# A change to a kernel

A Trainium2 kernel in raw Bass. Each change is traced through the code before it is run; then its result is given, and at the end why.

## The inputs

From the reference program:

~~~python
D_MODEL = 1024
BATCH = 1
SEQ = 256
DEPTH = 1
N_MEM = 256
EPS = 1e-6
GLA_HEADS = 4
GLA_DK = D_MODEL // 16
GLA_DV = D_MODEL // 8
GLA_RANK = 16
GLA_GATE_NORMALIZER = 16.0
GLA_CHUNK = 64
MOBA_HEADS = 4
MOBA_DH = D_MODEL // 16
MOBA_BLOCK = 256
MOBA_TOPK = 3
MOBA_QBLOCK = 128
MEM_HEADS = 4
MEM_DH = D_MODEL // 16
GLA_QK_W = GLA_HEADS * GLA_DK
GLA_V_W = GLA_HEADS * GLA_DV
MOBA_W = MOBA_HEADS * MOBA_DH
MEM_W = MEM_HEADS * MEM_DH
D_MIX = GLA_V_W + MOBA_W + MEM_W
IN_SPLITS = (GLA_QK_W, GLA_QK_W, GLA_V_W, GLA_V_W, GLA_RANK, MOBA_W, MOBA_W, MOBA_W, MEM_W)
D_IN = sum(IN_SPLITS)
N_GROUPS = 4
EXPERTS_PER_GROUP = 8
N_EXPERTS = N_GROUPS * EXPERTS_PER_GROUP
MOE_TOPK = 2
MOE_FF = D_MODEL // 2
MOE_BLOCK = 128
DEPTH_2 = 2
HEAD_DIM = 64
N_EVEN = (DEPTH_2 + 1) // 2
N_ODD = DEPTH_2 // 2
A_HEADS = D_MODEL // (4 * HEAD_DIM)
B_HEADS = D_MODEL // (2 * HEAD_DIM)
IDX_HEADS = 8
IDX_DIM = 64
TOPK_MAX = 256
C_HEADS = D_MODEL // HEAD_DIM
C_KV_HEADS = C_HEADS // 4
def setup_inputs(seed=0):
    out = dict(first_inputs(seed))
    for name, value in second_inputs(seed + 1).items():
        if name != "x":
            out[name + "_2"] = value
    return out
def setup_inputs(seed=0):
    import zlib
    import numpy as np
    out = dict(_drawn_inputs(seed))
    spreads = {}
    factors = {'mem_norm_g': 8.0,
     'gla_out_norm_g': 3.13,
     'moba_q_norm_g': 6.432,
     'moba_k_norm_g': 5.605,
     'mem_q_norm_g': 8.0,
     'mem_k_norm_g': 8.0,
     'b_router_group': 8.0,
     'b_router_expert': 3.456,
     'norm_mix_2': 3.986,
     'norm_ffn_2': 7.991,
     'qn_a_2': 8.0,
     'kn_a_2': 8.0,
     'lam_q1_2': 4.741,
     'lam_k1_2': 4.222,
     'lam_q2_2': 8.0,
     'lam_k2_2': 8.0,
     'subln_a_2': 35.774,
     'qn_b_2': 8.0,
     'kn_b_2': 8.0,
     'qn_c_2': 44.858,
     'kn_c_2': 50.283,
     'sinks_c_2': 64.0}
    for name, (base, spread) in spreads.items():
        noise = np.random.default_rng([zlib.crc32(name.encode()), seed]).standard_normal(out[name].shape)
        drawn = base * np.exp(spread * noise) if base else spread * noise
        out[name] = jnp.asarray(drawn.astype(out[name].dtype))
    for name, factor in factors.items():
        out[name] = (out[name] * factor).astype(out[name].dtype)
    return out
~~~

## The kernel

This version passes the check below. Parts that the changes do not touch are left out, as marked.

~~~python
import numpy as np
import concourse.bass as bass
from concourse import mybir
from contextlib import ExitStack
FP = mybir.dt.float32
FR = mybir.dt.float32r
I32 = mybir.dt.int32
U32 = mybir.dt.uint32
ALU = mybir.AluOpType
ACT = mybir.ActivationFunctionType
AXX = mybir.AxisListType.X
NEG = -1.0e30
EPS = 1e-6
# ... lines 14 to 20 stand in the diff
    def __call__(self, op, *args, up=None, **kw):
        if self.last:
            self.e.wait_ge(*self.last)
        sem = up or self.own
        op(*args, **kw).then_inc(sem, 1)
        self.n[sem.name] = self.n.get(sem.name, 0) + 1
        self.last = (sem, self.n[sem.name])
class Count:
    def __init__(self):
        self.n = {}
    def next(self, sem, by=1):
        self.n[sem.name] = self.n.get(sem.name, 0) + by
        return sem, self.n[sem.name]
    def now(self, sem):
        return sem, self.n[sem.name]
class Side:
# ... lines 37 to 47 left out
    def end(self):
# ... lines 49 to 54 left out
    def __init__(self, begin, side, use=None, lag=2):
        self.begin, self.side, self.use, self.lag, self.fed, self.then = begin, side, use, lag, [], {}
        self.begun = set()
    def ahead(self, i):
        self.begin(i)
        self.begun.add(i)
# ... lines 61 to 77 left out
    def product(self, i0, n, then):
        self.then[i0 + n - 1] = then
        for i in range(i0, i0 + n):
            self(i)
# ... lines 82 to 88 left out
        self.loads, self.ada_order, self.rows = [], [], {}
        self.chunks, self.first = [], {}
# ... lines 91 to 95 left out
    def feed(self, load, q):
        self.chunks.append((load, q))
# ... lines 98 to 106 left out
    def product(self, name, n, part=None):
        k = self.load("w", name)
        self.first[name] = len(self.chunks)
        for q in range(n):
            self.feed(k, q)
    def out_loads(self, j):
        self.moe["wo", j] = [self.load("w", ("wo", j, u)) for u in range(2)]
    def out_proj(self, j):
        self.first["wo", j] = len(self.chunks)
        for k in self.moe["wo", j]:
            for q in range(4):
                self.feed(k, q)
# ... lines 119 to 184 left out
    p.end = len(p.chunks)
    return p
def build(nc, A, out_ap, dbg):
    ctx = ExitStack()
    with ctx:
        part = [ctx]
        def sb(name, shape, dt=FP):
            return part[0].enter_context(nc.sbuf_tensor(name, shape, dt))
        def both(name, shape):
            with nc.sbuf_tensor(name + "_r", shape, FR) as rounded:
                pass
            return sb(name, shape), rounded
# ... lines 197 to 200 left out
        def sem(name):
            return ctx.enter_context(nc.semaphore(name))
        ring, ringR = both("ring", [128, NR, 4096])
# ... lines 204 to 210 stand in the diff
        gmask = sb("gmask", [128, 128])
        strict = sb("strict", [128, 128])
        negd = sb("negd", [128, 256])
        negw = sb("negw", [128, 256])
# ... lines 215 to 229 stand in the diff
        iot = sb("iot", [128, 32])
# ... lines 231 to 233 left out
        rt = sb("rt", [128, 2, 36])
# ... lines 235 to 238 left out
        wt = sb("wt", [128, 2, 32])
        M = sb("M", [128, 2, 32])
        rk = sb("rk", [128, 2, 32])
        m1 = sb("m1", [128, 32])
# ... lines 243 to 248 stand in the diff
        _, WF = both("W_a", [128, 3072])
        XF = [z[:, 1024 * i:1024 * i + 1024] for z in (WF, XXr) for i in range(3)]
# ... lines 251 to 260 stand in the diff
        scope()
        _, WFc = both("W_c", [128, 3072])
        XXc, XXcr = both("X_c", [128, 3084])
        XFc = [z[:, 1024 * i:1024 * i + 1024] for z in (WFc, XXcr) for i in range(3)]
        RRc, RFc = both("R_c", [128, 13312])
        R1c, R2c = RRc[:, 0:8192], RRc[:, 8192:13312]
        ps = [ctx.enter_context(nc.psum_tensor(f"ps{i}", [128, 512], FP)) for i in range(8)]
# ... lines 268 to 271 left out
        s_w = [sem(f"s_w{i}") for i in range(NR + MR)]
        s_part = [sem(f"s_part{i}") for i in range(4)]
# ... lines 274 to 279 stand in the diff
        s_xd, s_f = sem("s_x_added"), sem("s_feature")
# ... lines 281 to 290 left out
        s_gla = sem("s_gla")
        s_sc, s_mx, s_ex, s_nm, s_tr, s_cp, s_pv, s_oh, s_fin = [sem("s_attn_" + n) for n in (
            "scores", "max", "exp", "normed", "turned", "copied", "values", "out_hi", "out")]
# ... lines 294 to 301 stand in the diff
        s_sw, s_tg, s_sT, s_sx, s_xs = [sem("s_scatter_" + n) for n in ("slots", "turned", "sT", "product", "added")]
# ... lines 303 to 312 left out
        m0, m1_ = plan.experts[0], plan.experts[-1]
        order, slot, before = list(range(NR)), [], {}
# ... lines 315 to 321 stand in the diff
            order.append(z)
            slot.append(z)
# ... lines 324 to 332 stand in the diff
            freed[k] = (s_use, i + 1)
# ... lines 334 to 336 left out
            freed[k] = (s_mm, m + 1)
# ... lines 338 to 343 stand in the diff
        beside = {first["wo", j] + c for j in range(3) for c in range(2)}
        buf, last_use, previous = [], {}, []
        for i in range(nch):
# ... lines 347 to 350 left out
            previous.append(last_use.get(b))
# ... lines 352 to 358 stand in the diff
            return (cut(ring[:, slot[k], 1024 * q:1024 * q + 1024]), cut(ringR[:, slot[k], 1024 * q:1024 * q + 1024]),
                    cut(XF[buf[i]]))
# ... lines 361 to 377 left out
        blocks, later, rows_first = [], [], []
# ... lines 379 to 390 left out
        g_attn = rows_of(8, r128(A["attn_norm_g"][0]))[0]
        g_mem = rows_of(8, r128(A["mem_norm_g"][0]))[0]
# ... lines 393 to 413 left out
        g_ffn = gf8[:, :]
# ... lines 415 to 424 left out
        all_small = (s_ld1, 16 * len(later))
        two = lambda z, n: z.rearrange("p (a n) -> p a n", a=n)
        hL_a = RF[:, 11264:13312].rearrange("p (c n) -> p c n", c=8)
        hL_ma = RF[:, 8192:10240].rearrange("p (c n) -> p c n", c=8)
        memv = two(R1[:, 6144:8192], 2)
        mH = RF[:, 4096:6144].rearrange("p (c n) -> p c n", c=8)
        mL = hnF[:, :, :].rearrange("p a n -> p (a n)").rearrange("p (c n) -> p c n", c=8)
        gqT, gkT = two(R2[:, 0:512], 2), two(R2[:, 512:1024], 2)
        gv, gr, mqk, mvq = [two(R1[:, 1024 * i:1024 * i + 1024], 2) for i in range(4)]
        mkv, gl, gt = two(R1[:, 6144:7168], 2), two(R1[:, 7168:7680], 2), two(R1[:, 7680:8192], 2)
# ... lines 435 to 460 left out
        A8 = st[:, 96:104]
        xo = hn
# ... lines 463 to 468 stand in the diff
        row_gate = lambda l, i: l == 1 and i // 2 == 5
# ... lines 470 to 504 left out
        t1 = Attn(XX, hL_ma, [
# ... lines 506 to 515 left out
        t3 = Attn(XXc, hL_m, [
# ... lines 517 to 526 left out
        eg, pg, ex2, w2 = [two(st[:, a:b], 2) for a, b in ((64, 72), (72, 76), (76, 80), (80, 84))]
# ... lines 528 to 531 left out
        def sync(sp):
            def load(k):
# ... lines 534 to 541 stand in the diff
                    w = dst.rearrange("p (m c n) -> p m c n", m=2, c=8)
                    for m, name in enumerate(("ffn_gate_2", "ffn_up_2")):
                        sp.dma_start(w[:, m], nat(A[name][l], 0, 8, 256 * u, 256 * u + 256)).then_inc(s_w[slot[k]], 16)
                    return
                if what[0] == "ada":
                    _, l, i = what
                    src = nat(A["ada_w_2"][l], 0, 8, 512 * i, 512 * i + 512)
                elif what[0] == "moe":
                    _, name, g, q = what
                    w = A[name][0, 4 * g:4 * g + 4]
                    if whole(g, name):
                        rows_each = 4 if name == "w_down" else 8
                        src = w[q].rearrange("(p c) n -> p c n", c=rows_each)
                        dst = dst.rearrange("p (c n) -> p c n", c=rows_each)
                    elif name == "w_down":
                        src = w.rearrange("e (p c) n -> p e c n", c=4)[:, :, q, :]
                        dst = dst.rearrange("p (e n) -> p e n", e=4)
                    else:
                        src = w.rearrange("e (p c) n -> p e c n", c=8)[:, :, 2 * q:2 * q + 2, :]
                        dst = dst.rearrange("p (e c n) -> p e c n", e=4, c=2)
                    sp.dma_start(dst, src).then_inc(s_w[slot[k]], 16)
                    return
# ... lines 564 to 570 stand in the diff
                sp.dma_start(dst, src).then_inc(s_w[slot[k]], 16)
            for row, ap in rows_first:
                sp.dma_start(row, ap).then_inc(s_rows0, 16)
            for i in range(2):
                sp.dma_start(x[:, i, :], A["x"][0, 128 * i:128 * i + 128]).then_inc(s_x, 16)
            last_moe = plan.experts[-1]
            for k in range(last_moe + 2):
                load(k)
                if k == 1:
                    sp.dma_start(memv, A["mem"][0].rearrange("(a p) d -> p a d", p=128)).then_inc(s_mem, 16)
                if k == NR - 2:
                    for dst, ap in later:
                        sp.dma_start(dst, ap).then_inc(s_ld1, 16)
            sp.wait_ge(s_flag, 1)
            v = sp.value_load(flag[0:1, 0:1], min_val=0, max_val=256)
            with sp.If(v > NS):
                sp.wait_ge(s_sx, NX)
                for e in range(NX):
                    if e:
                        sp.wait_ge(s_op, 4 * e)
# ... lines 591 to 593 left out
                    if e:
                        sp.wait_ge(s_opd, e)
                    sp.dma_start(more[:, 2, :].rearrange("p (c n) -> p c n", c=4),
                                 A["w_down"][0, e].rearrange("(c p) n -> p c n", p=128)).then_inc(s_o[2], 16)
                sp.wait_ge(s_opd, NX)
            for k in range(last_moe + 2, nload):
                load(k)
            for a in range(2):
                for d in range(2):
                    sp.wait_ge(s_xd, 29 + 2 * a + d)
# ... lines 604 to 668 left out
        def scalar(act):
            S = Chain(act, s_act)
            C = Count()
            side, ev = Side(), set()
            steps = lambda n: iter(range(n))
            act_op = act.activation
            two4 = lambda z: z.rearrange("p (j n) -> p j n", j=4)
            def copy(out, in_, scale=1.0, up=None):
                S(act_op, out, in_, ACT.Copy, scale=scale, up=up)
# ... lines 678 to 686 left out
            def begin(i, XF):
                w, wl, wh = chunk(i, 1, XF)
                act.wait_ge(*arrived(i))
                if previous[i] is not None:
                    act.wait_ge(s_use, previous[i] + 1)
                copy(wh, w, up=s_hi)
                ada(("f", i))
            def evacuate(dst, bs, i):
                act.wait_ge(s_use, i + 1)
                for a in range(2):
                    copy(dst[:, a, :], ps[bs[a]][:, 0:dst.shape[2]], up=s_ev)
            def norm(dst, src, ss, ready, junk=None):
                for a in range(2):
                    for sem_, n in ready[a]:
                        act.wait_ge(sem_, n)
# ... lines 702 to 711 stand in the diff
                    if s_hred.name in C.n:
                        act.wait_ge(*C.now(s_hred))
# ... lines 714 to 719 left out
            def attend(n, beside, chunks=(), XF=None):
                at_n = attns[n]
                def ahead(u):
                    k = u - len(at_n.units) + len(chunks)
                    if k >= 0:
                        begin(chunks[k], XF)
# ... lines 726 to 749 left out
            def out_proj(j, tb, XF, attended):
                if j < 2:
                    act.wait_ge(s_gc, j + 1)
                    for c in range(4):
                        act.wait_ge(s_tp, tb + c + 1)
                        copy(hH[:, c, :], ps[4 + c][:, 0:256], scale=gc, up=s_tH)
                act.wait_ge(s_fin, attended)
                for c in range(2, 8):
                    begin(first["wo", j] + c, XF)
# ... lines 759 to 771 left out
            act.dma_start(wlr[:, :, :], A["w_in"][0][:, 1536:1552].rearrange("(c p) n -> p c n", p=128)).then_inc(s_ld0, 16)
            act.dma_start(wgk[0:16, :], A["w_gla_gk"][0]).then_inc(s_ld0, 16)
            act.dma_start(wgk[16:17, :], A["b_gla_gk"]).then_inc(s_ld0, 16)
# ... lines 775 to 781 stand in the diff
                act.wait_ge(s_use, first["gqk"] + 4)
# ... lines 783 to 786 left out
            def work_qk():
                act.wait_ge(s_gt, 1)
                S(act_op, gt, gt, ACT.Exp, scale=-1.0, up=s_ge)
                yield
                act.wait_ge(s_gp, 1)
                S(act_op, gt, gt, ACT.Ln, up=s_gn)
                yield
                yield
                yield from headnorm(heads(mqk), 8)
# ... lines 796 to 809 left out
            def ends(name, dst, bs, work):
                def then():
                    evacuate(dst, bs, first[name] + (1 if name == "tli" else 3))
                    side.add(work)
                return then
# ... lines 815 to 825 stand in the diff
            feed.product(first["mvq"], 4, ends("mvq", mvq, [0, 1], work_vq()))
            feed.product(first["gv"], 4, ends("gv", gv, [2, 3], steps(2)))
# ... lines 828 to 840 left out
            attend(1, 1, [first["wo", 0], first["wo", 0] + 1], XF)
# ... lines 842 to 851 stand in the diff
            S(act_op, w2[:, :, 1:2], w2[:, :, 1:2], ACT.Exp, up=s_w2x)
# ... lines 853 to 875 left out
            act.wait_ge(s_flag, 1)
            v = act.value_load(flag[0:1, 0:1], min_val=0, max_val=256)
            with act.If(v > NS):
                O = Chain(act, s_oa)
# ... lines 880 to 929 left out
# ... lines 930 to 936 stand in the diff
# ... lines 937 to 984 left out
        def vector(dve):
# ... lines 986 to 989 left out
            tt, ts, stt = dve.tensor_tensor, dve.tensor_scalar, dve.scalar_tensor_tensor
            def ada(point):
                for v, what in plan.rows.get(point, ()):
# ... lines 993 to 996 left out
                    elif what == "close":
                        dve.wait_ge(s_ac, v + 1)
                        dve.wait_ge(*all_small)
                        V(tt, modc[:, l, j, 4 * u:4 * u + 4], ps[7][:, 0:4],
                          adac[l][j][:, 4 * u:4 * u + 4], ALU.add, up=s_modc)
            def begin(i, XF):
                w, wl, wh = chunk(i, 1, XF)
                dve.wait_ge(s_hi, i + 1)
                V(tt, wl, w, wh.bitcast(FP), ALU.subtract, up=s_lo)
                ada(("f", i))
# ... lines 1007 to 1015 left out
            def root(var, n, up=None):
                w = var.shape[1]
                y, q = st[:, 168:168 + w], st[:, 200:200 + w]
                root_parts(var, var, n, y, q)
                V(stt, out=var, in0=q, scalar=0.5625, in1=y, op0=ALU.add, op1=ALU.mult, up=up)
            def norm(dst, src, ss):
                dve.wait_ge(*C.next(s_ss, 2))
                root(ss, 1024, up=s_rs)
                V(ts, dst[:, 0, :], src[:, 0, :], ss[:, 0:1], None, ALU.mult, up=s_hn0)
            def turn_rows(b):
# ... lines 1026 to 1036 stand in the diff
                for a in range(0, 2, m):
                    q = sc[:, 0:64 * n * m].rearrange("p (a h d) -> p a h d", a=m, d=64)
                    dve.wait_ge(*C.next(s_hsq))
# ... lines 1040 to 1049 left out
            def headturn(dst, m, gain, bs, scale=1.0):
                for i, c in enumerate(range(0, m, 2)):
                    w = min(2, m - c)
                    o, p = dst[:, c:c + w, :], ps[bs[i % len(bs)]][:, 0:256 * w].rearrange("p (k n) -> p k n", k=w)
                    dve.wait_ge(*C.next(s_ht))
# ... lines 1055 to 1060 left out
            def attend(n, beside, chunks=(), XF=None):
                at_n = attns[n]
                def ahead(u):
                    k = u - len(at_n.units) + len(chunks)
                    if k >= 0:
                        begin(chunks[k], XF)
# ... lines 1067 to 1104 left out
            def out_proj(j, gain, hL, XF):
                if gain:
                    V(ts, gc, gain[0], gain[1], None, ALU.mult, up=s_gc)
                    for c in range(4):
                        dve.wait_ge(*C.next(s_tH))
                        V(stt, out=hL[:, c, :], in0=ps[4 + c][:, 0:256], scalar=gc, in1=hH[:, c, :].bitcast(FP), op0=ALU.mult,
                          op1=ALU.subtract, up=s_tL)
                for c in range(2, 8):
                    begin(first["wo", j] + c, XF)
# ... lines 1114 to 1132 left out
            def add_xT(gate, n, end):
                for f in range(8):
                    if f == 7:
                        dve.wait_ge(s_use, end)
# ... lines 1137 to 1140 left out
            def modulated(l, which, n, hL, hooks={}):
# ... lines 1142 to 1151 left out
                def rest(f):
                    dve.wait_ge(*C.next(s_tH))
# ... lines 1154 to 1159 left out
            dve.wait_ge(s_iota, 2)
# ... lines 1161 to 1167 stand in the diff
            def work_qk():
                z = two(ps[7][:, :], 2)
                dve.wait_ge(s_z, 1)
                V(ts, gl, z, 0.0, None, ALU.min)
                V(stt, out=gt, in0=gl, scalar=-2.0, in1=z, op0=ALU.mult, op1=ALU.add, up=s_gt)
                yield
                dve.wait_ge(s_ge, 1)
                V(ts, gt, gt, 1.0, None, ALU.add, up=s_gp)
                yield
                dve.wait_ge(s_gn, 1)
                V(tt, gl, gl, gt, ALU.subtract)
                V(ts, gl, gl, 1.0 / 16.0, None, ALU.mult, up=s_gl)
                yield
                yield from headnorm(heads(mqk), 8, st[:, 128:144], 1.0)
# ... lines 1182 to 1196 left out
            def work_v():
# ... lines 1198 to 1200 left out
                for hp in range(2):
                    yield
                    for n in range(3):
# ... lines 1204 to 1206 left out
                            V(dve.tensor_copy, sst[:, hp, 0, :], p, up=s_sst)
# ... lines 1208 to 1219 stand in the diff
            for a, b, g in ((0, 2, g_mbq), (2, 6, g_qa), (6, 10, g_qb), (10, 18, g_qc)):
                V(ts, qcol[:, a:b], qcol[:, a:b], g, None, ALU.mult)
            dve.wait_ge(s_rowx, 1)
            V(ts, cs[:, :], cs[:, :], 1.0, None, ALU.add)
# ... lines 1224 to 1229 stand in the diff
            feed.product(first["gr"], 4, lambda: None)
# ... lines 1231 to 1265 left out
            attend(1, 1, [first["wo", 0], first["wo", 0] + 1], XF)
            side.end()
# ... lines 1268 to 1286 stand in the diff
                for a in range(2):
                    V(dve.max, out=top[:, a, :], in_=src[:, a, :])
# ... lines 1289 to 1296 left out
            V(dve.tensor_reduce, le, prod.rearrange("p a g n -> p a n g"), AXX, ALU.add)
            top8(le)
# ... lines 1299 to 1304 stand in the diff
            V(ts, pg[:, :, 1:2], w2[:, :, 1:2], 1.0, None, ALU.add)
            V(dve.reciprocal, pg, pg)
# ... lines 1307 to 1328 stand in the diff
                    V(tt, sel[:, g % 2, a], br, bi[:, 0:4, :], ALU.is_equal, up=s_sel)
# ... lines 1330 to 1340 left out
            def lambdas():
                dve.wait_ge(s_lamp, 1)
# ... lines 1343 to 1348 stand in the diff
                    dve.wait_ge(s_tg, 2)
                bw = wt[:, a, :].unsqueeze(2).to_broadcast([128, 32, 32])
# ... lines 1351 to 1377 left out
            dve.wait_ge(s_flag, 1)
            v = dve.value_load(flag[0:1, 0:1], min_val=0, max_val=256)
# ... lines 1380 to 1385 stand in the diff
                    for j in range(4):
# ... lines 1387 to 1539 left out
        def tensor(pe):
# ... lines 1541 to 1544 left out
            def take(*banks):
                for b in banks:
                    if b in free:
                        pe.wait_ge(*free.pop(b))
            def mm(out, lhsT, rhs, start, stop):
                return pe.matmul(out, lhsT, rhs, start=start, stop=stop, skip_group_check=True)
            def tr(out, in_):
                n = in_.shape[0]
                return pe.transpose(out, in_, ident[0:n, 0:n])
            def ada(point):
                for v, what in plan.rows.get(point, ()):
                    l, i, k = plan.ada_order[v]
                    take(7)
                    if what == "run":
                        w = ring[:, slot[k], :].rearrange("p (c n) -> p c n", c=8)
                        pe.wait_ge(*landed[k])
# ... lines 1561 to 1578 left out
            def turn_rows(b):
                a, n = blocks[b]
# ... lines 1581 to 1594 stand in the diff
            def product(feed, name, bs, xH, xL, XF, then, n=512, tb=None):
                count = n // 128
                for q in range(count):
                    how[first[name] + q] = (bs, n, q, q == count - 1, xH, xL, XF, tb)
                feed.product(first[name], count, then)
            def use(i):
                bs, n, q, last, xH, xL, XF, tb = how[i]
# ... lines 1602 to 1606 left out
                for c in range(k):
                    if tb is not None:
                        pe.wait_ge(s_tL, tb + k * q + c + 1)
# ... lines 1610 to 1613 left out
                t.then_inc(s_use, 1)
# ... lines 1615 to 1665 left out
            def out_proj(j, hL, XF, tb):
                if j < 2:
                    for c in range(4):
                        take(4 + c)
                        for a in range(2):
                            t = tr(ps[4 + c][:, 128 * a:128 * a + 128], mix[:, a, 128 * c:128 * c + 128])
                        t.then_inc(s_tp, 1)
                        free[4 + c] = C.next(s_tL)
                def used(i):
                    c = i - first["wo", j]
                    if c == 0:
                        take(0, 1, 2, 3, 4)
                    if j < 2 and c < 4:
                        pe.wait_ge(s_tL, tb + c + 1)
                    if j:
                        features(i, c, 7, hH, hL, XF)
                    else:
                        rows_by_row(i, c, c == 7, hH, hL, XF)
                feed = Feed(begin, side, used)
                for c in range(8):
                    feed(first["wo", j] + c)
                feed.drain()
# ... lines 1688 to 1747 left out
            def use_gqk(i):
# ... lines 1749 to 1758 left out
                t.then_inc(s_use, 1)
# ... lines 1760 to 1769 left out
            def work_qk():
                take(7)
                pe.wait_ge(s_lr, 1)
                pe.wait_ge(s_ld0, 48)
                for a in range(2):
                    t = mm(ps[7][:, 256 * a:256 * a + 256], lrT[:, 128 * a:128 * a + 128], wgk[:, :], True, True)
                t.then_inc(s_z, 1)
                free[7] = (s_gt, 1)
                yield from steps(7)
            def work_vq():
                for hp in range(2):
# ... lines 1781 to 1784 left out
                    t.then_inc(s_cu, 1)
# ... lines 1786 to 1791 stand in the diff
                    for hp in range(2):
# ... lines 1793 to 1810 left out
            feed.product(first["gqk"], 4, then_gqk)
# ... lines 1812 to 1822 stand in the diff
            feed.drain()
# ... lines 1824 to 1856 left out
# ... lines 1857 to 1888 stand in the diff
# ... lines 1889 to 1893 left out
                    free[6 + h] = (s_xg, 2 * g + h + 1)
# ... lines 1895 to 1901 stand in the diff
                        pe.wait_ge(*landed[k])
# ... lines 1903 to 1910 left out
# ... lines 1911 to 1916 stand in the diff
# ... lines 1917 to 1937 left out
            def lambdas():
# ... lines 1939 to 1941 left out
                mm(ps[7][:, 1:17], ones[0:1, :], rows[0:1, 40:56], True, True).then_inc(s_lamp, 1)
                free[7] = (s_lam, 1)
            def down(g):
# ... lines 1945 to 1967 left out
                for j in range(4):
                    n = 12 * g + 8 + j
                    w = place(plan.experts[n]).rearrange("p (e n) -> p e n", e=4)
                    pe.wait_ge(*landed[plan.experts[n]])
# ... lines 1972 to 1999 left out
            pe.wait_ge(s_flag, 1)
# ... lines 2001 to 2006 stand in the diff
# ... lines 2007 to 2203 left out
~~~

## The check

Each version is built for the chip and then run in the instruction-level simulator with its race detector on. The run must end, and the outputs must be finite and agree with the reference within bounds. A version can fail by a data race, a semaphore race, a deadlock, NaN or inf, wrong values, a read of memory that it has not written, or a refusal by the build. The simulator fills memory that was never written with NaN and refuses most reads of bytes that still belong to an earlier tile. The race detector takes semaphore waits and drains, with what follows from them, as order. Queue order serves between TensorE's matmuls and transposes, except in the row-tile case below; on another engine it does not order a compute instruction's write after an earlier compute instruction's read, whatever the distance. It also counts as data races, when nothing orders them, two engines on one PSUM bank and 32-partition quadrant, reads included; two matmuls from different row tiles of one tiling mode into one bank and quadrant; and two Pool instructions in which different Q7 cores both read or both write the same 16 partitions, the cores being counted from each operand's start partition. A wait on an engine's compute instruction covers its earlier compute instructions. Most reads of SBUF or PSUM bytes last written under another tensor's name are refused, padding included.

## Change 1, to the kernel above

~~~diff
--- before.py
+++ after.py
@@ -14,7 +14,7 @@
 NS = 32
 NR = 5
 NX = 32
-MR = 3
+MR = 4
 class Chain:
     def __init__(self, e, own):
         self.e, self.own, self.n, self.last = e, own, {}, None
@@ -204,7 +204,6 @@
         x = sb("x", [128, 2, 1024])
         xT = x[:, :, :].rearrange("p a n -> p (a n)").rearrange("p (f n) -> p f n", f=8)
         hn, hnF = both("hn", [128, 2, 1024])
-        hT, hH = both("hT", [128, 8, 256])
         sc = sb("sc", [128, 1024])
         ident = sb("ident", [128, 128])
         ones = sb("ones", [128, 128])
@@ -215,15 +214,12 @@
         st = sb("st", [128, 256])
         cols = sb("cols", [128, 256])
         gf8 = sb("gf8", [128, 8])
-        wr = sb("wr", [128, 8, 36])
-        wlr = sb("wlr", [128, 8, 16])
         wgk = sb("wgk", [17, 256])
         rows = sb("rows", [1, 512])
         flag = sb("flag", [1, 1], I32)
         modc = sb("modc", [128, 2, 6, 8])
         gates = sb("gates", [128, 1024])
         cs = sb("cs", [128, 8])
-        acc = sb("acc", [128, 512])
         csr = sb("csr", [128, 8, 32])
         qcol = sb("qcol", [128, 18])
         zero = sb("zero", [128, 1])
@@ -243,6 +239,12 @@
         wo = sb("wo", [128, 2, 32])
         scI = sc[:, 768:1024].bitcast(I32)
         mix = hn
+        with nc.sbuf_tensor("last_place", [128, 4096], FP) as last_place:
+            pass
+        acc = sb("acc", [128, 512])
+        wr = sb("wr", [128, 8, 36])
+        wlr = sb("wlr", [128, 8, 16])
+        hT, hH = both("hT", [128, 8, 256])
         scope()
         RR, RF = both("R_a", [128, 13312])
         XX, XXr = both("X_a", [128, 3084])
@@ -251,10 +253,11 @@
         wlrF = sb("wlrF", [128, 2, 8, 16], FR)
         R1, R2 = RR[:, 0:8192], RR[:, 8192:13312]
         scope()
+        sb("rest_of_last_place", [128, 1120])
         xg = sb("xg", [128, 2, 8, 128])
         sel = sb("sel", [128, 2, 2, 4, 32])
         hs = sb("hs", [128, 512])
-        more = sb("more", [128, MR, 4096])
+        more = sb("more", [128, MR - 1, 4096])
         sT = sb("sT", [128, 8, 256])
         hid = sb("hid", [128, 4, 128])
         yv = sb("yv", [128, 1024])
@@ -274,6 +277,7 @@
         s_ident, s_iota, s_negcopy, s_slopes = [sem("s_" + n) for n in ("ident", "iota", "negcopy", "slopes")]
         s_ct, s_cols = sem("s_rows_turned"), sem("s_cols")
         s_ss, s_rs, s_hn0, s_hn1 = [sem("s_" + n) for n in ("ss", "rstd", "hn0", "hn1")]
+        s_ot, s_oc = sem("s_over_turned"), sem("s_over_hT")
         s_tp, s_tH, s_tL = sem("s_turned"), sem("s_tH"), sem("s_tL")
         s_mtD = sem("s_modulated")
         s_hi, s_lo, s_use, s_half = sem("s_hi"), sem("s_lo"), sem("s_use"), sem("s_half")
@@ -294,8 +298,8 @@
         s_rowx, s_cs, s_ar, s_acp, s_ac, s_gate, s_modc = [sem("s_ada_" + n) for n in ("row_exp", "cs", "run", "copied", "closed", "gate", "col")]
         s_gc = sem("s_gc")
         s_rt0, s_rt1 = sem("s_router_turned_dve"), sem("s_router_turned_act")
-        s_lgp, s_lgT, s_lgt, s_lg, s_eg, s_egx, s_w2, s_w2x, s_M, s_rank, s_flag = [sem("s_router_" + n) for n in (
-            "logits", "logits_copied", "logits_turned", "read", "eg", "eg_exp", "w2", "w2_exp", "M", "rank", "flag")]
+        s_lgp, s_lg, s_eg, s_egx, s_w2, s_w2x, s_M, s_rank, s_flag = [sem("s_router_" + n) for n in (
+            "logits", "read", "eg", "eg_exp", "w2", "w2_exp", "M", "rank", "flag")]
         s_sel, s_gx, s_xg = [sem("s_gather_" + n) for n in ("sel", "product", "out")]
         s_mm, s_si, s_mul, s_ht_, s_hid, s_y = [sem("s_moe_" + n) for n in (
             "slot", "silu", "hid", "turned", "copied", "y")]
@@ -315,7 +319,7 @@
         last_in = {}
         for k in range(nload):
             if k == m0:
-                order += range(NR, NR + MR)
+                order = [2, 0, 1, NR, 3, 4] + list(range(NR + 1, NR + MR))
             if k == m1_ + 1:
                 order = [z for z in order if z < NR]
             z = order.pop(0)
@@ -324,9 +328,9 @@
             before[k] = last_in.get(z)
             last_in[z] = k
         landed, used = [], [0] * (NR + MR)
-        in_parts = m1_ + 1
+        in_parts = {0: 16, m1_ + 1: 32}
         for k, what in enumerate(plan.loads):
-            used[slot[k]] += 32 if what[0] == "gu" else 0 if k == in_parts else 16
+            used[slot[k]] += 32 if what[0] == "gu" else 0 if k in in_parts else 16
             landed.append((s_w[slot[k]], used[slot[k]]))
         freed = {}
         for i, (k, q) in enumerate(plan.chunks):
@@ -338,6 +342,8 @@
         def whole(g, name):
             return not (g == 0 and name != "w_down") and not (g == NX // 4 - 1 and name == "w_down")
         def place(k):
+            if slot[k] == NR + MR - 1:
+                return last_place[:, :]
             return ring[:, slot[k], :] if slot[k] < NR else more[:, slot[k] - NR, :]
         first = plan.first
         nch = plan.end
@@ -352,7 +358,7 @@
             last_use[b] = i
         def arrived(i):
             k, q = plan.chunks[i]
-            return (s_part[q], 16) if k == in_parts else landed[k]
+            return (s_part[q], in_parts[k]) if k in in_parts else landed[k]
         def chunk(i, a, XF):
             k, q = plan.chunks[i]
             cut = lambda z: z.rearrange("p (a b) -> p a b", a=a)
@@ -463,6 +469,7 @@
         sq = lambda f: sc[:, 256 * (f % 4):256 * (f % 4) + 256]
         rb = two(sc[:, 0:256], 2)
         half = lambda f: slice(256 * (f % 2), 256 * (f % 2) + 256)
+        turned_x4 = lambda a, h: ps[4 + 2 * a + h][:, :].rearrange("p (c n) -> p c n", c=4)
         bank = (0, 0, 1, 1, 2, 2, 3, 4)
         block_of = lambda f: ps[bank[f]][:, half(f) if f < 6 else slice(0, 256)]
         pair = lambda u: ((2, 3), (5, 6), (0, 1))[u % 3]
@@ -534,8 +541,13 @@
                 what = plan.loads[k]
                 if before[k] is not None:
                     sp.wait_ge(*freed[before[k]])
-                elif slot[k] >= NR:
-                    sp.wait_ge(s_hn0, 3)
+                elif slot[k] == NR:
+                    sp.wait_ge(s_fin, t1.end)
+                    sp.wait_ge(s_gla, 8)
+                elif slot[k] > NR:
+                    sp.wait_ge(s_use, first["wo", 0] + 8)
+                    if slot[k] == NR + MR - 1:
+                        sp.wait_ge(s_lgp, 2)
                 dst = place(k)
                 if what[0] == "gu":
                     _, l, u = what
@@ -564,7 +576,7 @@
                 else:
                     src = source(what[1])
                 dst = dst[:, 0:src.shape[1] * src.shape[2]].rearrange("p (a b) -> p a b", a=src.shape[1])
-                if k == in_parts:
+                if k in in_parts:
                     for q in range(4):
                         sp.dma_start(dst[:, 2 * q:2 * q + 2, :], src[:, 2 * q:2 * q + 2, :]).then_inc(s_part[q], 16)
                     return
@@ -702,10 +714,11 @@
                     S(act_op, (junk or dst)[:, a, :], src[:, a, :], ACT.Square, accum_out=ss[:, a:a + 1], up=s_ss)
                 act.wait_ge(*C.next(s_rs))
                 copy(dst[:, 1, :], src[:, 1, :], scale=ss[:, 1:2], up=s_hn1)
-            def turn_parts(dH, gain, tb, bs):
+            def turn_parts(dH, gain, tb, bs, hooks={}):
                 for c in range(8):
                     act.wait_ge(s_tp, tb + c + 1)
                     copy(dH[:, c, :], ps[bs[c % len(bs)]][:, 0:256], scale=gain[:, c:c + 1], up=s_tH)
+                    hooks.get(c, lambda: None)()
             def headnorm(src, n):
                 m = 2 if n <= 4 else 1
                 for a in range(0, 2, m):
@@ -775,7 +788,8 @@
             act.wait_ge(s_ident, 1)
             norm(hn, x, st[:, 24:26], [[(s_x, 32)], []])
             act.wait_ge(s_cols, 1)
-            turn_parts(hH, g_attn, 0, [0, 1, 2, 3])
+            feed = Feed(lambda i: begin(i, XF), side)
+            turn_parts(hH, g_attn, 0, [0, 1, 2, 3], {2 * i + 1: lambda i=i: feed.ahead(i) for i in range(3)})
             act.wait_ge(s_ld0, 48)
             copy(wlrF[:, 0], wlr[:, :, :], up=s_wlrh)
             def then_gqk():
@@ -815,11 +829,12 @@
             def then_r():
                 evacuate(gr, [0, 1], first["gr"] + 3)
                 S(act_op, gr, gr, ACT.Silu, up=s_r)
-            feed = Feed(lambda i: begin(i, XF), side)
             feed.product(first["gqk"], 4, then_gqk)
-            feed.product(first["mqk"], 4, ends("mqk", mqk, [0, 1], work_qk()))
+            feed.then[first["mqk"] + 3] = ends("mqk", mqk, [0, 1], work_qk())
             norm(memv, memv, st[:, 26:28], [[(s_mem, 16), (s_tp, 8)], []], junk=hn)
-            turn_parts(mH, g_mem, 8, [2, 3])
+            for i in range(4):
+                feed(first["mqk"] + i)
+            turn_parts(mH, g_mem, 8, [2, 3, 5, 6], {2 * i + 1: lambda i=i: feed.ahead(first["mkv"] + i) for i in range(2)})
             act.wait_ge(s_cols, 3)
             S(act_op, cs[:, :], cnd, ACT.Exp, scale=-1.0, up=s_rowx)
             feed.product(first["mkv"], 4, ends("mkv", mkv, [2, 3], headnorm(heads(mkv[:, :, 0:256]), 4)))
@@ -842,10 +857,13 @@
             side.end()
             ada(("o", 0))
             out_proj(0, 16, XF, t1.end)
-            norm(hn, x, st[:, 24:26], [[(s_xd, 2)], [(s_xd, 4)]])
-            for c in range(1, 8, 2):
-                act.wait_ge(s_tp, 20 + c + 1)
-                copy(hT[:, c, :], ps[4 + c % 2][:, 0:256], scale=g_ffn[:, c:c + 1], up=s_rt1)
+            for a in range(2):
+                act.wait_ge(s_xd, 2 * a + 2)
+                S(act_op, hn[:, a, :], x[:, a, :], ACT.Square, accum_out=st[:, 24 + a:25 + a], up=s_ss)
+                act.wait_ge(s_tp, 20 + 2 * a + 1)
+                copy(hT[:, 0:4, 128 * a:128 * a + 128], turned_x4(a, 0), up=s_rt1)
+            act.wait_ge(*C.next(s_rs))
+            copy(hn[:, 1, :], x[:, 1, :], scale=st[:, 25:26], up=s_hn1)
             act.wait_ge(s_eg, 1)
             S(act_op, eg, eg, ACT.Exp, up=s_egx)
             act.wait_ge(s_w2, 1)
@@ -930,7 +948,7 @@
             attend(3, 2, [first["wo", 1], first["wo", 1] + 1], XFc)
             side.end()
             ada(("o", 1))
-            out_proj(1, 28, XFc, t3.end)
+            out_proj(1, 24, XFc, t3.end)
             def ffn(l, n, added):
                 def fin(u):
                     act.wait_ge(s_use, first["gu", l] + 4 * u + 4)
@@ -1026,11 +1044,12 @@
                 a, n = blocks[b]
                 dve.wait_ge(s_ct, b + 1)
                 V(dve.tensor_copy, cols[:, a:a + n], ps[7][:, 0:n], up=s_cols)
-            def turn_parts(dH, dL, gain, bs):
+            def turn_parts(dH, dL, gain, bs, hooks={}):
                 for c in range(8):
                     dve.wait_ge(*C.next(s_tH))
                     V(stt, out=dL[:, c, :], in0=ps[bs[c % len(bs)]][:, 0:256], scalar=gain[:, c:c + 1],
                       in1=dH[:, c, :].bitcast(FP), op0=ALU.mult, op1=ALU.subtract, up=s_tL)
+                    hooks.get(c, lambda: None)()
             def headnorm(src, n, ss, scale):
                 sums = two(ss[:, 0:2 * n], 2)
                 m = 2 if n <= 4 else 1
@@ -1161,7 +1180,8 @@
             V(dve.tensor_copy, iot[:, :], iotI[:, :])
             turn_rows(0)
             norm(hn, x, st[:, 24:26])
-            turn_parts(hH, hL_a, g_attn, [0, 1, 2, 3])
+            feed = Feed(lambda i: begin(i, XF), side)
+            turn_parts(hH, hL_a, g_attn, [0, 1, 2, 3], {2 * i + 1: lambda i=i: feed.ahead(i) for i in range(3)})
             V(dve.memset, lrT[:, :], 1.0)
             dve.wait_ge(s_wlrh, 1)
             V(tt, wlrF[:, 1], wlr[:, :, :], wlrF[:, 0].bitcast(FP), ALU.subtract, up=s_wlr)
@@ -1208,12 +1228,13 @@
                         else:
                             V(stt, out=sst[:, hp, n, :], in0=sst[:, hp, n - 1, :], scalar=dec[:, 4 * hp + n:4 * hp + n + 1],
                               in1=p, op0=ALU.mult, op1=ALU.add, up=s_sst)
-            feed = Feed(lambda i: begin(i, XF), side)
             ends = lambda work: lambda: side.add(work)
             feed.product(first["gqk"], 4, lambda: None)
-            feed.product(first["mqk"], 4, ends(work_qk()))
+            feed.then[first["mqk"] + 3] = ends(work_qk())
             norm(memv, memv, st[:, 26:28])
-            turn_parts(mH, mL, g_mem, [2, 3])
+            for i in range(4):
+                feed(first["mqk"] + i)
+            turn_parts(mH, mL, g_mem, [2, 3, 5, 6], {2 * i + 1: lambda i=i: feed.ahead(first["mkv"] + i) for i in range(2)})
             turn_rows(1)
             turn_rows(2)
             dve.wait_ge(s_slopes, 36)
@@ -1224,6 +1245,11 @@
             V(dve.reciprocal, cs[:, :], cs[:, :])
             V(stt, out=cs[:, :], in0=cs[:, :], scalar=1.0 / 32.0, in1=cnd, op0=ALU.mult, op1=ALU.mult)
             V(dve.tensor_copy, csr[:, :, :], cs[:, :].unsqueeze(2).to_broadcast([128, 8, 32]), up=s_cs)
+            dve.wait_ge(*all_small)
+            V(tt, wr[:, :, :], wr[:, :, :], g_ffn.unsqueeze(2).to_broadcast([128, 8, 36]), ALU.mult)
+            dve.wait_ge(s_ct, 4)
+            for a in range(2):
+                V(dve.tensor_copy, rt[:, a, :], ps[7][:, 0:36], up=s_cols if a else None)
             feed.product(first["mkv"], 4, ends(headnorm(heads(mkv[:, :, 0:256]), 4, st[:, 128:144], 1.0)))
             feed.product(first["mvq"], 4, ends(work_vq()))
             feed.product(first["gv"], 4, ends(work_v()))
@@ -1268,19 +1294,19 @@
             ada(("o", 0))
             out_proj(0, (g_gla, 1.0), hL_ma, XF)
             add_x(None, 1, first["wo", 0] + 8)
-            norm(hn, x, st[:, 24:26])
-            for c in range(0, 8, 2):
-                dve.wait_ge(s_tp, 20 + c + 1)
-                V(ts, hT[:, c, :], ps[4][:, 0:256], g_ffn[:, c:c + 1], None, ALU.mult, up=s_rt0)
             lg8 = le8
             V(dve.memset, lg8[:, :, :], NEG)
             wide = lambda ap, n: ap.to_broadcast([128, 2, n])
-            lg = two(ps[6][:, 0:128], 2)
-            dve.wait_ge(s_lgp, 1)
-            V(dve.tensor_copy, sc[0:36, 0:256], ps[7][0:36, 0:256], up=s_lgT)
-            dve.wait_ge(s_lgt, 1)
-            V(dve.tensor_copy, lg8[:, :, 0:4], lg[:, :, 0:4])
-            V(dve.tensor_copy, rt[:, :, :], lg[:, :, 0:36], up=s_lg)
+            for a in range(2):
+                dve.wait_ge(s_tp, 20 + 2 * a + 2)
+                V(dve.tensor_copy, hT[:, 4:8, 128 * a:128 * a + 128], turned_x4(a, 1), up=s_rt0)
+            dve.wait_ge(*C.next(s_ss, 2))
+            root(st[:, 24:26], 1024, up=s_rs)
+            for a in range(2):
+                dve.wait_ge(s_lgp, a + 1)
+                V(stt, out=rt[:, a, :], in0=ps[a][:, 0:36], scalar=st[:, 24 + a:25 + a], in1=rt[:, a, :], op0=ALU.mult,
+                  op1=ALU.add, up=s_lg)
+            V(dve.tensor_copy, lg8[:, :, 0:4], rt[:, :, 0:4])
             oh, le = two(m1[:, 0:8], 2), two(m1[:, 8:24], 2)
             prod = rk[:, :, :].rearrange("p a (g n) -> p a g n", g=4)
             def top8(src):
@@ -1299,6 +1325,11 @@
             V(tt, w2[:, :, 1:2], top[:, :, 1:2], top[:, :, 0:1], ALU.subtract, up=s_w2)
             V(dve.tensor_copy, ex2, tix[:, :, 0:2])
             V(stt, out=ex2, in0=wide(tif[:, :, 0:1], 2), scalar=8.0, in1=ex2, op0=ALU.mult, op1=ALU.add)
+            iot2 = iot[:, :].unsqueeze(1).to_broadcast([128, 2, 32])
+            V(tt, wt[:, :, :], iot2, wide(ex2[:, :, 0:1], 32), ALU.is_equal)
+            V(tt, rk[:, :, :], iot2, wide(ex2[:, :, 1:2], 32), ALU.is_equal)
+            V(tt, M[:, :, :], wt[:, :, :], rk[:, :, :], ALU.add, up=s_M)
+            V(ts, hn[:, 0, :], x[:, 0, :], st[:, 24:25], None, ALU.mult, up=s_hn0)
             dve.wait_ge(s_egx, 1)
             V(dve.tensor_reduce, pg[:, :, 0], eg, AXX, ALU.add)
             dve.wait_ge(s_w2x, 1)
@@ -1307,22 +1338,14 @@
             V(dve.tensor_copy, w2[:, :, 0:1], pg[:, :, 1:2])
             V(tt, w2[:, :, 1:2], w2[:, :, 1:2], pg[:, :, 1:2], ALU.mult)
             V(tt, w2, w2, wide(pg[:, :, 0:1], 2), ALU.mult)
-            iot2 = iot[:, :].unsqueeze(1).to_broadcast([128, 2, 32])
-            V(tt, M[:, :, :], iot2, wide(ex2[:, :, 0:1], 32), ALU.is_equal)
-            V(tt, wt[:, :, :], M[:, :, :], wide(w2[:, :, 0:1], 32), ALU.mult)
-            V(tt, rk[:, :, :], iot2, wide(ex2[:, :, 1:2], 32), ALU.is_equal)
+            V(tt, wt[:, :, :], wt[:, :, :], wide(w2[:, :, 0:1], 32), ALU.mult)
             V(tt, wo[:, :, :], rk[:, :, :], wide(w2[:, :, 1:2], 32), ALU.mult)
             V(tt, wt[:, :, :], wt[:, :, :], wo[:, :, :], ALU.add)
-            V(tt, M[:, :, :], M[:, :, :], rk[:, :, :], ALU.add, up=s_M)
             r_ = rk[:, :, :]
             dve.wait_ge(s_rank, 1)
-            V(ts, r_, two(ps[6][:, 0:64], 2), 1.0, None, ALU.add)
+            V(ts, r_, two(ps[3][:, 0:64], 2), 1.0, None, ALU.add)
             V(tt, r_, r_, M[:, :, :], ALU.mult)
             V(ts, r_, r_, -1.0, None, ALU.add)
-            V(ts, wo[:, :, :], r_, float(NS), None, ALU.is_ge)
-            V(tt, wo[:, :, :], wo[:, :, :], wt[:, :, :], ALU.mult)
-            V(dve.tensor_reduce, st[:, 88:89], ps[6][:, 64:96], AXX, ALU.max)
-            V(dve.tensor_copy, flag[0:1, 0:1], st[0:1, 88:89], up=s_flag)
             def select(g):
                 for a in range(2):
                     br = rk[:, a, 4 * g:4 * g + 4].unsqueeze(2).to_broadcast([128, 4, 32])
@@ -1343,6 +1366,10 @@
                 V(ts, nsinks, ps[7][:, 1:17], -1.0, None, ALU.mult)
                 V(dve.tensor_copy, lam, ps[7][:, 0:1], up=s_lam)
             select(0)
+            V(ts, wo[:, :, :], r_, float(NS), None, ALU.is_ge)
+            V(tt, wo[:, :, :], wo[:, :, :], wt[:, :, :], ALU.mult)
+            V(dve.tensor_reduce, st[:, 88:89], ps[3][:, 64:96], AXX, ALU.max)
+            V(dve.tensor_copy, flag[0:1, 0:1], st[0:1, 88:89], up=s_flag)
             gathered(0)
             for a in range(2):
                 if a:
@@ -1380,6 +1407,9 @@
             with dve.If(v > NS):
                 O = Chain(dve, s_odv)
                 dve.wait_ge(s_xs, NX)
+                for c in range(8):
+                    dve.wait_ge(s_ot, c + 1)
+                    O(ts, hT[:, c, :], ps[4 + c % 2][:, 0:256], g_ffn[:, c:c + 1], None, ALU.mult, up=s_oc)
                 for e in range(NX):
                     O(dve.tensor_copy, rb, wo[:, :, e:e + 1].to_broadcast([128, 2, 128]), up=s_ow)
                     dve.wait_ge(s_owp, e + 1)
@@ -1581,14 +1611,14 @@
                 take(7)
                 tr(ps[7][:, 0:n], sc[0:n, 128 * b:128 * b + 128]).then_inc(s_ct, 1)
                 free[7] = (s_cols, b + 1)
-            def turn(src, bs, lay=None):
-                for c in range(8):
+            def turn(src, bs, blocks=range(8)):
+                for c in blocks:
                     b = bs[c % len(bs)]
                     take(b)
                     for a in range(2):
-                        t = tr(ps[b][:, 128 * a:128 * a + 128], src[:, a, c::8] if lay else src[:, a, 128 * c:128 * c + 128])
+                        t = tr(ps[b][:, 128 * a:128 * a + 128], src[:, a, 128 * c:128 * c + 128])
                     t.then_inc(s_tp, 1)
-                    free[b] = C.next((s_rt1 if c % 2 else s_rt0) if lay else s_tL)
+                    free[b] = C.next(s_tL)
             def begin(i):
                 ada(("f", i))
             how = {}
@@ -1786,6 +1816,7 @@
                     free[4 + hp] = (s_cum, hp + 1)
                 yield from steps(6)
             def work_v():
+                yield from steps(3)
                 for a in range(2):
                     take(4 + a)
                     pe.wait_ge(s_gT, 1)
@@ -1812,11 +1843,21 @@
             product(feed, "mqk", [0, 1], hH, hL_a, XF, ends(work_qk()))
             pe.wait_ge(s_hn0, 2)
             pe.wait_ge(s_hn1, 2)
-            turn(memv, [2, 3])
+            turn(memv, [2, 3, 5, 6], range(4))
+            how[first["mkv"]] = ([2, 3], 512, 0, False, mH, mL, XF, 8)
+            feed(first["mkv"])
+            turn(memv, [2, 3, 5, 6], range(4, 8))
             pe.wait_ge(*all_small)
             turn_rows(1)
             turn_rows(2)
-            product(feed, "mkv", [2, 3], mH, mL, XF, ends(steps(3)), tb=8)
+            take(7)
+            mm(ps[7][:, 0:36], ones[0:1, :], rows[0:1, 0:36], True, True).then_inc(s_ct, 1)
+            free[7] = (s_cols, 4)
+            for q in range(1, 4):
+                how[first["mkv"] + q] = ([2, 3], 512, q, q == 3, mH, mL, XF, 8)
+            feed.then[first["mkv"] + 3] = ends(steps(3))
+            for q in range(1, 4):
+                feed(first["mkv"] + q)
             product(feed, "mvq", [0, 1], hH, hL_a, XF, ends(work_vq()))
             product(feed, "gv", [2, 3], hH, hL_a, XF, ends(work_v()))
             product(feed, "gr", [0, 1], hH, hL_a, XF, lambda: None)
@@ -1857,32 +1898,32 @@
             pe.wait_ge(s_gla, 8)
             pe.wait_ge(s_fin, t1.end)
             out_proj(0, hL_ma, XF, 16)
+            for a in range(2):
+                pe.wait_ge(s_xd, 2 * a + 2)
+                for h in range(2):
+                    take(4 + 2 * a + h)
+                    for c in range(4):
+                        t = tr(turned_x4(a, h)[:, c, :], x[:, a, 4 * h + c::8])
+                    t.then_inc(s_tp, 1)
+                free[4 + 2 * a], free[5 + 2 * a] = C.next(s_rt1), C.next(s_rt0)
+            for a in range(2):
+                take(a)
+                pe.wait_ge(s_rt0, a + 1)
+                pe.wait_ge(s_rt1, a + 1)
+                for c in range(8):
+                    t = mm(ps[a][:, 0:36], hT[:, c, 128 * a:128 * a + 128], wr[:, c, :], c == 0, c == 7)
+                t.then_inc(s_lgp, 1)
+                free[a] = (s_lg, a + 1)
+            take(3)
+            pe.wait_ge(s_M, 1)
+            mm(ps[3][:, 0:32], strict[:, :], M[:, 0, :], True, True)
+            mm(ps[3][:, 32:64], ones[:, :], M[:, 0, :], True, False)
+            mm(ps[3][:, 32:64], strict[:, :], M[:, 1, :], False, True)
+            mm(ps[3][:, 64:96], ones[:, :], M[:, 0, :], True, False)
+            mm(ps[3][:, 64:96], ones[:, :], M[:, 1, :], False, True).then_inc(s_rank, 1)
+            free[3] = (s_flag, 1)
             pe.wait_ge(s_hn0, 3)
             pe.wait_ge(s_hn1, 3)
-            turn(hn, [4, 5], "p8")
-            take(7)
-            pe.wait_ge(s_rt0, 4)
-            pe.wait_ge(s_rt1, 4)
-            for c in range(8):
-                mm(ps[7][0:36, 0:256], wr[:, c, :], hT[:, c, :], c == 0, False)
-            for a in range(2):
-                t = mm(ps[7][0:36, 128 * a:128 * a + 128], rows[0:1, 0:36], ones[0:1, :], False, True)
-            t.then_inc(s_lgp, 1)
-            free[7] = (s_lgT, 1)
-            take(6)
-            pe.wait_ge(s_lgT, 1)
-            for a in range(2):
-                t = tr(ps[6][:, 64 * a:64 * a + 36], sc[0:36, 128 * a:128 * a + 128])
-            t.then_inc(s_lgt, 1)
-            free[6] = (s_lg, 1)
-            take(6)
-            pe.wait_ge(s_M, 1)
-            mm(ps[6][:, 0:32], strict[:, :], M[:, 0, :], True, True)
-            mm(ps[6][:, 32:64], ones[:, :], M[:, 0, :], True, False)
-            mm(ps[6][:, 32:64], strict[:, :], M[:, 1, :], False, True)
-            mm(ps[6][:, 64:96], ones[:, :], M[:, 0, :], True, False)
-            mm(ps[6][:, 64:96], ones[:, :], M[:, 1, :], False, True).then_inc(s_rank, 1)
-            free[6] = (s_flag, 1)
             def gather(g):
                 for h in range(2):
                     take(6 + h)
@@ -1895,7 +1936,7 @@
             def up(g, m):
                 take(m)
                 if m == 0:
-                    pe.wait_ge(s_xg, 2 * g + 2)
+                    pe.wait_ge(s_xg, 2 * g + (1 if g == 0 else 2))
                 if whole(g, ("w_gate", "w_up")[m]):
                     loads = plan.experts[12 * g + 4 * m:12 * g + 4 * m + 4]
                     for k in loads:
@@ -1911,6 +1952,8 @@
                 for q in range(4):
                     n = 12 * g + 4 * m + q
                     w = place(plan.experts[n]).rearrange("p (e c n) -> p e c n", e=4, c=2)
+                    if m == 0 and q == 2:
+                        pe.wait_ge(s_xg, 2)
                     pe.wait_ge(*landed[plan.experts[n]])
                     for c in range(2):
                         for e in range(4):
@@ -2001,6 +2044,13 @@
             v = pe.value_load(flag[0:1, 0:1], min_val=0, max_val=256)
             with pe.If(v > NS):
                 pe.wait_ge(s_xs, NX)
+                for c in range(8):
+                    if c >= 2:
+                        pe.wait_ge(s_oc, c - 1)
+                    for a in range(2):
+                        t = tr(ps[4 + c % 2][:, 128 * a:128 * a + 128], hn[:, a, c::8])
+                    t.then_inc(s_ot, 1)
+                pe.wait_ge(s_oc, 8)
                 for e in range(NX):
                     pe.wait_ge(s_ow, e + 1)
                     for a in range(2):
~~~

### Trace

1. The diff, in order.
- `MR` goes 3 to 4. `hT`, `wr`, `wlr` and `acc` move under a passed-over `last_place`. The second scope gains `rest_of_last_place` of 1120 columns, and `more` keeps 3 places.
- New semaphores `s_ot` and `s_oc`; `s_lgT` and `s_lgt` go.
- Slot order from `m0` becomes `[2, 0, 1, 5, 3, 4, 6, 7, 8]`.
- `in_parts` becomes a dict, so load 0 is split over `s_part`.
- First-use waits of the extra slots change from `s_hn0` 3.
- `turn_parts` gains hooks; chunks 0 to 2 and mkv 0 and 1 begin early, and `mqk` moves behind the memory norm.
- The router turns raw `x` through banks 4 to 7, scales `wr` by the gain, seeds `rt` with the bias, and uses banks 0, 1 and 3.
- The overflow branch rebuilds `hT`. PE `work_v` gains three steps, and the flag is computed later.

2. `last_place`. The columns behind it are `acc` 512, `wr` 8·36 = 288, `wlr` 8·16 = 128 and `hT` 8·256 = 2048, together 2976. Adding 1120 gives 4096, so `last_place` ends exactly where `xg` starts. Its first load waits `s_use` at `first["wo", 0] + 8` and `s_lgp` 2. The second logit group is the last printed reader of `hT` and `wr` in that phase, so that reuse is ordered. Later uses of `acc` stand in lines left out.

3. Load 0 in parts. Its four DMAs each add 16 to one `s_part[q]`, and `arrived` returns 16 for k = 0 and 32 for `m1_ + 1`. Could the second increment come before the first wait? The later load waits `freed[before[k]]`, long after chunk q of load 0 was used, and use follows the ScalarE wait. Its `used` addend is 0 both times, so the `s_w` counts stay consistent.

4. Early begins. ScalarE runs tH 1, 2, then `begin(0)`; VectorE runs tL 1, 2, then waits `s_hi` 1. Bank 0 for block 4 needs only tL 1. No cycle arises. For memory, `ahead` begins chunks 8 and 9, while PE has already used chunks up to 5. With six buffers, chunk 8 cannot need a later use than that if the buffers rotate. Whether `plan.rows` has an entry at mkv's first chunks is left out.

5. Bias. `s_ct` reaches 3 from three `turn_rows`, then 4 from the product into bank 7. VectorE waits 4, and its second copy raises `s_cols` to 4, matching `free[7] = (s_cols, 4)`. PE waits `s_cols` 3 by `take(7)`, which VectorE gives before it waits for 4. `ones` as `[1,128]` and `rows[0:1, 0:36]` give `[128,36]`: legal shapes, and each token row gets the bias.

6. Router. `s_tp` is 8 + 8 + 4 = 20 before it. Half a gives 20+2a+1 (ScalarE, banks 4 and 6) and 20+2a+2 (VectorE, banks 5 and 7). The total is 24, which is the new base of `out_proj(1, 24, ...)`. `x[:, a, 4*h + c::8]` keeps feature 8p + 4h + c in block 4h + c, the layout of the old `c::8`. Logits land in banks 0 and 1, and VectorE waits `s_lgp` a+1. The gain in `wr` and the row scale in `rt` commute with the product. The values hold.

7. Squares write `hn`, which is `mix`. ScalarE waits `s_xd` 2 and 4 first, which follows `out_proj`, whose transposes read `mix`. VectorE's write of `hn[:, 0, :]` follows its wait on `s_ss`. Ordered.

8. First use of slot NR = 5. The lines are `elif slot[k] == NR: sp.wait_ge(s_fin, t1.end)` and `sp.wait_ge(s_gla, 8)`. Which bytes does `more[:, 0]` cover? In the second scope: `rest_of_last_place` 1120, `xg` 2·8·128 = 2048, `sel` 2·2·4·32 = 512, `hs` 512. The sum is 4192, so `more[:, 0]` is columns 4192 to 8288, counted from the scope's base. The first scope opens at the same base with `R_a`, so these are columns 4192 to 8288 of `RR`/`RF`. Every load form there (4·2·512, 8·512, 4·1024) fills 4096 columns.

9. What lives at 8192 to 8288? `hL_ma = RF[:, 8192:10240]` with c of 8 and n of 256, so these are the first 96 columns of its block c = 0. The old start was 3072, ending at 7168 inside `R1`; the added 1120 carries the end past 8192.

10. Is block 0 of `hL_ma` finished when `s_fin` and `s_gla` are reached? PE does `pe.wait_ge(s_gla, 8)` and `pe.wait_ge(s_fin, t1.end)` and only then calls `out_proj(0, hL_ma, XF, 16)`. There it transposes `mix`; VectorE then writes `hL[:, c, :]` for c = 0..3 after `s_tH`, and PE reads block 0 in the first wo chunk. All of it comes after the very values that release the DMA. SP and VectorE then proceed independently: the DMA write of columns 8192 to 8288 and VectorE's write, then PE's read, have no semaphore between them.

11. Could an earlier SP wait cover it? SP first passes loads in slots 2, 0 and 1, each waiting `freed[before[k]]`. If one of those had held a wo load, `s_use` of wo 0 would order the DMA. The left-out plan decides which loads those slots held. Slots rotate 0 to 4, and the new order puts 3 and 4 behind slot 5, with an explicit `s_fin`/`s_gla` wait that would be empty had `s_use` of wo already passed. So the wo pair most likely sits in 3 and 4, and slot 5 is filled while `out_proj` runs.

12. Slots 6 and 7 wait `s_use` at wo + 8, so their overlap with `R2` and `XX` is closed. PE `work_v` with three more steps may meet VectorE at a different chunk; the side bodies are left out, so no cycle can be shown.

13. Weighing: counts, banks and router values close. The fault standing is the 96 columns of `hL_ma`, overwritten by a DMA whose release precedes their writing and reading. The race detector would meet it as unordered writes by the DMA and VectorE, before any wrong value is compared. The forecast is a data race, with the left-out load plan as the remaining doubt.

Verdict before the run: it fails with a data race (chance of passing: 17 in 100).

### Result

The version failed with a data race.

~~~text
RaceCondition: Single-core race (core 0)
WRITE(R_a_r) without proper synchronization with prior op WRITE(more) that updates s_w5 to 16, but this WRITE only waited on s_w5 >= 0. The prior op is SDMA packets on HWDGE queue of SP (qSPDynamicHW) engines 0,1,2,3,4,5,6,7,8,9,10,11,12,13,14,15 (#63 on engine 0).
Prior Instruction I-127 :  SP DMACopy wait:S[s_gla]>=8 out=[dt.float32@more_set:[[12288, 128], [1024, 4], [1, 1024]]] in=[dt.float32@in_w_gate_dram_set+3072:[[4096, 128], [524288, 4], [1, 1024]]] queue=qSPDynamicHW mode=Copy oob_is_err=True cce_op=AluOpType.bypass single_packet=False ant_dge_precooked=True  update:S[s_w5]+=16
Current Instruction I-4091 : DVE TensorScalarPtr wait:S[s_gc]>=1 out=[dt.float32r@R_a_r_set+8192:[[13312, 128], [1, 256]]] in=[dt.float32@ps4_set:[[512, 128], [1, 256]], dt.float32@st_set+96:[[256, 128], [1, 1]], dt.float32@hT_r_set:[[2048, 128], [1, 256]]] op0=AluOpType.mult reverse0=False op1=AluOpType.subtract reverse1=False apply_transpose=False is_tensor_scalar_addr=False is_scalar_tensor_tensor=True is_tensor_tensor_scan=False negate_second_output=False  update:S[s_tL]++1
~~~

## Trying a fix

Step 10 found it: the `more` write is SP's first slot-5 load, released by `s_gla` 8; the `R_a_r` write at 8192 is VectorE's block 0 of `hL_ma`. SP must also wait until wo chunk 0 has read that block, `s_use` at `first["wo", 0] + 1`.

~~~diff
--- before.py
+++ after.py
@@ -545,4 +545,5 @@
                     sp.wait_ge(s_fin, t1.end)
                     sp.wait_ge(s_gla, 8)
+                    sp.wait_ge(s_use, first["wo", 0] + 1)
                 elif slot[k] > NR:
                     sp.wait_ge(s_use, first["wo", 0] + 8)
~~~

The 96 shared columns lie in block 0 alone, which VectorE writes before the wait on `s_tL` for chunk 0 and which PE likely reads only in that chunk. SP still loads slot 5 before the last chunks. A deadlock would need a load queued behind it that chunk 0 requires, and slots 3 and 4 likely hold wo. Hidden races over `acc` in `last_place`, or in the moved router, remain the larger doubt. Chance of passing: 72 in 100.

The patched version passed the check.

The pass, with no run on a chip, bears out the release as the fault. The added wait cures it: the slot 5 load and every load queued behind it now wait for wo chunk 0. That only chunk 0 reads the block, and that slots 3 and 4 hold wo, were guesses at left-out lines.

## Why change 1 failed

The checker's rule decides the case: between a DMA and VectorE only semaphore waits and drains, with what follows from them, give order, and a release by the same counts does not order the two accesses with each other. Before the change, slot 5 spanned 3072 to 7168, and every extra slot's first load waited for `s_hn0` 3, which followed `out_proj`.

A run on a chip could give wrong values. The Trainium skill's overview page calls unsynchronised access to the same memory a real hazard. A load landing first has the last 96 columns of its weights overwritten; one landing between the write and TensorE's read spoils `hL_ma`.

The trace in hindsight. The forecast was right, by the true cause. Steps 8 to 10 decided it, and they hold: 4192 to 8288 against 8192, and a release that comes before `out_proj` writes. The counts recompute: 2976 + 1120 = 4096, 8 + 8 + 4 = 20, then 24. Step 11 rested on the left-out load plan ("most likely sits in 3 and 4"); the message settles the point that mattered, since no earlier wait ordered the load with VectorE's write. Steps 2, 3, 4 and 12 also leaned on left-out lines; the patched version, which keeps those hunks, closes them for the simulator only.

To carry over. When a change shifts a buffer laid over an earlier scope, or releases its first load sooner, add up its new start and end, and check each old tensor in that range against the new wait, including tensors written after the wait is met.
